# A change to a kernel

A Trainium2 kernel in Tile. Each change is traced through the code before it is run; then its result is given, and at the end why.

## The inputs

From the reference program:

~~~python
D_MODEL = 1024
BATCH = 1
SEQ = 2048
DEPTH = 1
N_META = 16
GRID_W = 64
HEAD_DIM = 64
N_Q_HEADS = 8
N_KV_HEADS = 2
GQA_GROUP = N_Q_HEADS // N_KV_HEADS
ATTN_WIDTH = N_Q_HEADS * HEAD_DIM
KV_WIDTH = N_KV_HEADS * HEAD_DIM
FOURIER_GROUPS = 8
FOURIER_GROUP_DIM = 64
FOURIER_WIDTH = FOURIER_GROUPS * FOURIER_GROUP_DIM
MIX_WIDTH = FOURIER_WIDTH + ATTN_WIDTH
IN_WIDTH = 2 * FOURIER_WIDTH + ATTN_WIDTH + 2 * KV_WIDTH + ATTN_WIDTH
SPLIT_POINTS = (FOURIER_WIDTH, 2 * FOURIER_WIDTH, 2 * FOURIER_WIDTH + ATTN_WIDTH,
                2 * FOURIER_WIDTH + ATTN_WIDTH + KV_WIDTH,
                2 * FOURIER_WIDTH + ATTN_WIDTH + 2 * KV_WIDTH)
Q_BLOCK = 128
ROPE_THETA = 10000.0
AXIS_ROT_DIM = HEAD_DIM // 2
AXIS_N_FREQ = AXIS_ROT_DIM // 2
EPS = 1e-6
CHUNK = 64
QBLK = 128
P_DIM = 256
MLA_HEADS = 8
Q_LORA = 256
KV_LORA = 128
NOPE_D = 64
ROPE_D = 32
V_D = 64
ML_HEADS = 4
ML_HD = 128
ML_W = ML_HEADS * ML_HD
CONV_K = 4
MIX_W = MLA_HEADS * V_D + ML_W
TOP_K = 2
def setup_inputs(seed=0):
    out = dict(first_inputs(seed))
    for name, value in second_inputs(seed + 1).items():
        if name != "x":
            out[name + "_2"] = value
    return out
def setup_inputs(seed=0):
    import zlib
    import numpy as np
    out = dict(_drawn_inputs(seed))
    spreads = {}
    factors = {'b_fmix': 3.063,
     'q_norm_g': 8.0,
     'k_norm_g': 8.0,
     'q_norm_g_2': 5.097,
     'kv_norm_g_2': 4.708,
     'b_igate_2': 64.0,
     'ml_skip_2': 12.637,
     'b_router_group_2': 55.755,
     'b_router_expert_2': 23.401,
     'norm_ple_g_2': 38.911,
     'conv_b_2': 6.967,
     'mh_norm_g_2': 6.497,
     'norm_ffn_g_2': 3.478}
    for name, (base, spread) in spreads.items():
        noise = np.random.default_rng([zlib.crc32(name.encode()), seed]).standard_normal(out[name].shape)
        drawn = base * np.exp(spread * noise) if base else spread * noise
        out[name] = __import__('jax').numpy.asarray(drawn.astype(out[name].dtype))
    for name, factor in factors.items():
        out[name] = (out[name] * factor).astype(out[name].dtype)
    return out
~~~

## The kernel

This version passes the check below. Parts that the changes do not touch are left out, as marked.

~~~python
import itertools
import math
from contextlib import ExitStack
import numpy as np
import concourse.bass as bass
import concourse.tile as tile
from concourse import mybir
from concourse.masks import make_identity
F32 = mybir.dt.float32
F32R = mybir.dt.float32r
BF = mybir.dt.bfloat16
I32 = mybir.dt.int32
# ... lines 13 to 15 left out
PSUM = bass.MemoryType.PSUM
# ... lines 17 to 20 left out
D = 1024
class Env:
    def __init__(self, nc, tc, dram):
        self.nc, self.tc, self.d = nc, tc, dram
        self.side = "left"
    def pool(self, name, bufs, **k):
        k.setdefault("side", self.side)
        return self.tc.tile_pool(name=name, bufs=bufs, reuse_waits="tile", **k)
    def flip(self):
        self.side = "right" if self.side == "left" else "left"
    def beside(self, gen):
        self.flip()
        next(gen)
        self.flip()
# ... lines 35 to 38 left out
    def constants(self, pool):
        nc = self.nc
        self.ident = pool.tile([128, 128], F32, name="ident")
# ... lines 42 to 48 left out
        self.cols = pool.tile([128, 3, 64], F32, name="cols")
# ... lines 50 to 52 left out
def split(e, hi, lo, src, scale=None, eng=None):
    nc = e.nc
    if scale is None:
        nc.scalar.activation(hi, src, AF.Copy)
        (eng or nc.vector).tensor_tensor(lo, src, f32(hi), op=ALU.subtract)
    else:
        nc.scalar.activation(hi, src, AF.Copy, scale=scale)
        nc.vector.scalar_tensor_tensor(lo, src, scale, f32(hi), op0=ALU.mult, op1=ALU.subtract)
# ... lines 61 to 81 left out
    return bass.AP(tensor=ap.tensor, offset=ap.offset, ap=[[0, p], [1, n]])
HEAD = 42
def phase_a(e, beside):
    nc, tc, d = e.nc, e.tc, e.d
    FIN = e.scratch("FIN", [L, 512])
    FG = e.scratch("FG", [512, S])
    AG = e.scratch("AG", [512, S])
# ... lines 89 to 93 left out
    with ExitStack() as st:
        pool = lambda n, b, **k: st.enter_context(e.pool(n, b, **k))
        cst = pool("a_cst", 1)
        wp = pool("a_w", 2)
        ld = pool("a_ld", 2)
# ... lines 99 to 101 left out
        early = st.enter_context(ExitStack())
# ... lines 103 to 106 left out
        gcol = cst.tile([128, 8], F32, name="gcol")
# ... lines 108 to 112 left out
        U = {}
# ... lines 114 to 117 left out
        def prep(t):
            n = NM if t == 16 else 128
            src = d["meta_tokens"] if t == 16 else x[t * 128:(t + 1) * 128, :]
# ... lines 121 to 127 left out
            if t == 16:
                hi, lo = mhi, mlo
            else:
# ... lines 131 to 134 left out
                hi, lo = (u[:, :, c:c + 128] for u in U[t // 4])
# ... lines 136 to 141 left out
        def qk_post(name, p, t, n, r0):
# ... lines 143 to 152 left out
            src = qn
            if t != 16:
# ... lines 155 to 166 left out
                src = t1
            pend.append((name, src, nh, n, r0))
        def qk_store():
            name, src, nh, n, r0 = pend.pop(0)
# ... lines 171 to 182 left out
        for half in range(2):
            toks = list(range(8 * half, 8 * half + 8)) + ([16] if half == 0 else [])
            for ci, (name, c0, cn) in enumerate(chunks):
                whi = wp.tile([128, 8, 512], F32R, name="whi")
                wlo = wp.tile([128, 8, 512], F32R, name="wlo")
                for k in range(8):
                    ws = ld.tile([128, 512], F32, name="ws", bufs=3)
                    nc.sync.dma_start(ws[:, :cn], w_in[k * 128:(k + 1) * 128, c0:c0 + cn])
                    split(e, whi[:, k, :cn], wlo[:, k, :cn], ws[:, :cn], gcol[:, k:k + 1])
                if name in ("fin", "kv", "q"):
                    for i, t in enumerate(toks):
                        n = NM if t == 16 else 128
                        if ci == 0:
                            ahead = toks[i + (2 if half == 0 else 4):][:1]
# ... lines 197 to 200 left out
                        if t == 16:
                            hi, lo = mhi, mlo
                        else:
                            c = (t % 4) * 128
                            hi, lo = (u[:, :, c:c + 128] for u in U[t // 4])
# ... lines 206 to 224 left out
                else:
                    dst = FG if name == "fg" else AG
                    for m in range(4):
                        for q in range(2 * half, 2 * half + 2):
# ... lines 229 to 235 left out
                            hi, lo = U[q]
# ... lines 237 to 243 left out
def rope1_table():
    rows = S // 64
# ... lines 246 to 281 left out
def fourier(e, psum, side):
    nc, d = e.nc, e.d
    FIN = e.scratch("FIN", [L, 512])
    FG = e.scratch("FG", [512, S])
    MIXT = e.scratch("MIXT", [1024, S])
    YD = e.scratch("YD", [22, 48 * 2, 512])
    with ExitStack() as st:
# ... lines 289 to 319 left out
        yield
        wk = pool("b_2", 2)
        for c in range(4):
# ... lines 323 to 325 left out
            for k2 in range(22):
# ... lines 327 to 332 left out
                yield
            frf = fr.rearrange("p r a b -> p r (a b)")
            for q in range(4):
# ... lines 336 to 343 left out
                yield
def phase_c(e, side):
    nc, tc, d = e.nc, e.tc, e.d
    AG = e.scratch("AG", [512, S])
# ... lines 348 to 355 left out
    with ExitStack() as st:
        other = "left" if side == "right" else "right"
        near = lambda n, b, **k: st.enter_context(e.pool(n, b, side=other, **k))
        far = lambda n, b, **k: st.enter_context(e.pool(n, b, side=side, **k))
        qp = [far("c_q0", 1)]
        kp = [far("c_k0", 1)]
        ld = far("c_ld", 1)
        hd = far("c_hd", 3)
        pmx = far("c_pmx", 2, space=PSUM)
        K = {}
        Q = {}
        def load_kv(g):
            kh = kp[g].tile([128, L], F32R, name="kh")
            kl = kp[g].tile([65, L], F32R, name="kl")
            for half in range(2):
                kf = ld.tile([128, L // 2], F32, name="kf")
                c = slice(half * (L // 2), (half + 1) * (L // 2))
# ... lines 373 to 377 left out
            vf = ld.tile([128, 17, 64], F32, name="vf")
# ... lines 379 to 382 left out
            for p, sl in ((128, slice(0, 16)), (NM, slice(16, 17))):
# ... lines 384 to 389 left out
        def load_q(u):
            h, b = divmod(u, NB)
            qf = ld.tile([64, QB], F32, name="qf", bufs=2)
# ... lines 393 to 402 left out
        def max_step(u, s):
# ... lines 404 to 407 left out
            if j < 4:
                nc.tensor.matmul(p, t1[:, i * 128:(i + 1) * 128], kh[:, j * 512:(j + 1) * 512], start=True, stop=True)
                nc.vector.reduce_max(mx[:, i, j:j + 1], p, axis=AX.X)
            else:
                nc.tensor.matmul(p[:, :NM], t1[:, i * 128:(i + 1) * 128], kh[:, S:L], start=True, stop=True)
                nc.vector.reduce_max(mx[:, i, j:j + 1], p[:, :NM], axis=AX.X)
        def max_done(u):
            t1, t2, ag, mx = Q[u]
            m = hd.tile([128, 8], F32, name="m")
            nc.vector.reduce_max(m, mx, axis=AX.X)
            return m
        def max_turn(u, m):
            t2 = Q[u][1]
            p = pmx.tile([128, 512], F32, name="pmx")
            nc.tensor.transpose(p[:8, :128], m, e.ident)
# ... lines 423 to 425 left out
        NU = 8 * NB
        load_kv(0)
        load_q(0)
        yield
        for s in range(40):
            max_step(0, s)
            yield
        max_turn(0, max_done(0))
        yield
        qp.append(far("c_q1", 1))
        beside = fourier(e, lambda: pmx.tile([128, 512], F32, name="pmx"), side)
        kp.append(near("c_k1", 1))
        qp.append(near("c_q2", 1))
# ... lines 439 to 445 left out
        def scores(u, i):
# ... lines 447 to 449 left out
            p = pss.tile([128, QB], F32, name="ps")
            for j in range(QB // 512):
                c = slice(j * 512, (j + 1) * 512)
# ... lines 453 to 455 left out
            nc.scalar.activation(pe[:n], p[:n], AF.Exp, scale=0.125)
# ... lines 457 to 461 left out
        def values(u, i, between):
# ... lines 463 to 467 left out
            for j in range(QB // 512):
                if j:
                    between()
                c = slice(j * 512, (j + 1) * 512)
# ... lines 472 to 474 left out
        def finish(u):
# ... lines 476 to 478 left out
            for j, acc in enumerate(A.pop(u)):
# ... lines 480 to 490 left out
        steps = [(u, i) for u in range(NU) for i in range(17)]
        todo = []
        turn = None
        def next_max(i):
            nonlocal turn
            if todo:
                max_step(*todo.pop(0))
                if not todo:
                    turn = i + 1, u + 1, max_done(u + 1)
        for n, (u, i) in enumerate(steps):
# ... lines 501 to 508 left out
            if n >= LAG:
                values(*steps[n - LAG], lambda: next_max(i))
            if turn and i == turn[0]:
                max_turn(*turn[1:])
                turn = None
            next_max(i)
            if i >= 13 or i % 4 == 3:
                next(beside, None)
                if i >= 14:
                    next(beside, None)
        for n in range(len(steps) - LAG, len(steps)):
            values(*steps[n], lambda: None)
        for _ in beside:
            pass
def load_split(*args, **kw):
    g = split_steps(*args, **kw)
    w = next(g)
# ... lines 526 to 553 stand in the diff
        pool = lambda n, b, **k: st.enter_context(e.pool(name + n, b, **k))
        if not early:
            op, wp = pool("o", 2), pool("w", 1)
        stage = pool("st", 2)
        ld = pool("ld", 2)
        mp = [pool("m0", 1)]
        if early:
            wp = pool("w", 1)
        ps = pool("ps", 2, space=PSUM)
        M = {}
        def load(t):
            mf = ld.tile([128, 8, 128], F32, name="mf")
            nc.sync.dma_start(mf, MIX.rearrange("(k p) s -> p k s", p=128)[:, :, t * 128:(t + 1) * 128])
            M[t] = mf
        def halve(t):
            mh = mp[t > 0].tile([128, 8, 128], F32R, name="mh")
            ml = mp[t > 0].tile([128, 8, 128], F32R, name="ml")
            split(e, mh, ml, M.pop(t))
            return mh, ml
        W = []
        for j in range(2):
            W.append(load_split(e, wp, stage, w, 1024, 512, f"w{j}", c0=j * 512))
            if j == 0:
                load(0)
                first = halve(0)
        load(1)
        if early:
            yield
# ... lines 582 to 584 left out
        mp.append(pool("m1", 2))
        xp = pool("x", 2)
# ... lines 587 to 591 left out
        for t in range(16):
            r = slice(t * 128, (t + 1) * 128)
            if t and t + 1 < 16:
                load(t + 1)
            mh, ml = halve(t) if t else first
            xt = xp.tile([128, D], F32, name="xt")
            nc.sync.dma_start(xt, res[r, :])
            p = ps.tile([128, D], F32, name="p")
            for j, (wh, wl) in enumerate(W):
# ... lines 601 to 606 left out
def phase_d(e):
# ... lines 608 to 621 left out
    yield from project_out(e, MIXT, d["w_out"][0], d["x"][0], d["final_g"], "d_", post, False)
def phase_e(e, then):
# ... lines 624 to 633 left out
    with ExitStack() as st:
        pool = lambda n, b, **k: st.enter_context(e.pool(n, b, **k))
        cst = pool("e_cst", 1)
        ld = pool("e_ld", 3)
# ... lines 638 to 641 left out
        wp = pool("e_w", 1)
        pt = pool("e_pt", 2, space=PSUM)
        pm = pool("e_pm", 3, space=PSUM)
        gcol = cst.tile([128, 8], F32, name="gcol")
        nc.sync.dma_start(gcol, d["norm_mix_g_2"][0].rearrange("(k p) -> p k", p=128))
# ... lines 647 to 652 left out
        for k in range(8):
            ws = ld.tile([128, 512], F32, name="ws")
            rows = w_in[k * 128:(k + 1) * 128]
            nc.sync.dma_start(ws[:, :416], rows[:, :416])
            nc.sync.dma_start(ws[:, 416:NT], rows[:, 1440:1448])
            split(e, th[:, k], tl[:, k], ws[:, :NT], gcol[:, k:k + 1])
        fh, fl = load_split(e, wp, ld, w_in, 1024, 1024, "f", gcol, 416)
        U = {}
        GB = 256
# ... lines 662 to 668 left out
        def prep(g):
            hi = ut.tile([128, 8, GB], F32R, name="uhi")
            lo = ut.tile([128, 8, GB], F32R, name="ulo")
            for i in range(GB // 128):
                t = g * (GB // 128) + i
                xt = ld.tile([128, D], F32, name="xt", bufs=2)
# ... lines 675 to 680 left out
                c = slice(i * 128, (i + 1) * 128)
                for j in range(2):
                    p = pt.tile([128, 4, 128], F32, name="pt")
                    for a in range(4):
                        nc.tensor.transpose(p[:, a, :], xt[:, (4 * j + a) * 128:(4 * j + a + 1) * 128], e.ident)
                    split(e, hi[:, 4 * j:4 * j + 4, c], lo[:, 4 * j:4 * j + 4, c], p)
            U[g] = (hi, lo)
        prep(0)
        pend = []
        def tm_store():
            t, cn = pend.pop(0)
            c = slice(t * 128, (t + 1) * 128)
            pp = pt.tile([128, 4, 128], F32, name="pt")
            for a in range(3):
                nc.tensor.transpose(pp[:, a, :], cn[:, a * 128:(a + 1) * 128], e.ident)
            nc.tensor.transpose(pp[:72, 3, :], cn[:, 384:456], e.ident)
# ... lines 697 to 703 left out
        for g in range(NG):
            if g + 1 < NG:
                prep(g + 1)
            else:
                e.beside(then)
            hi, lo = U.pop(g)
            for i in range(GB // 128):
                t = g * (GB // 128) + i
                c = slice(i * 128, (i + 1) * 128)
                p = pm.tile([128, 512], F32, name="pm")
                for k in range(8):
                    mm3(e, p[:, :NT], (hi[:, k, c], lo[:, k, c]), (th[:, k], tl[:, k]), k == 0, k == 7)
# ... lines 716 to 728 left out
                pend.append((t, cn))
                if len(pend) > 1:
                    tm_store()
            s = slice(g * GB, (g + 1) * GB)
# ... lines 733 to 735 left out
            for m in range(8):
                p = pm.tile([128, 512], F32, name="pm")
                c = slice(m * 128, (m + 1) * 128)
                for k in range(8):
                    mm3(e, p[:, :GB], (fh[:, k, c], fl[:, k, c]), (hi[:, k], lo[:, k]), k == 0, k == 7)
                ev = wk.tile([128, GB], F32, name="ev")
                if m < 4:
                    nc.vector.tensor_copy(xm[:, m, 3:], p[:, :GB])
                    nc.sync.dma_start(XM[c, s], xm[:, m, 3:])
                    nc.scalar.activation(ev, xm[:, m, 0:GB], AF.Identity, scale=taps[:, m, 0:1], bias=taps[:, m, 4:5])
# ... lines 746 to 757 left out
def phase_r(e):
    nc, tc, d = e.nc, e.tc, e.d
    CT = e.scratch("CT", [32, S])
    ST = e.scratch("ST", [32, S])
# ... lines 762 to 766 left out
        nc.sync.dma_start(pos, bass.AP(tensor=d["positions_2"].tensor, offset=d["positions_2"].offset, ap=[[0, 16], [256, 8], [1, 256]]))
# ... lines 768 to 790 left out
def phase_f(e, then):
# ... lines 792 to 796 left out
    ST = e.scratch("ST", [32, S])
# ... lines 798 to 802 left out
    GB = 512
    with ExitStack() as st:
        pool = lambda n, b, **k: st.enter_context(e.pool(n, b, **k))
        wp = pool("f_w", 1)
        wsp = pool("f_ws", 1)
        xp = [pool("f_x0", 1)]
        X = {}
        def load(g):
            c = slice(g * GB, (g + 1) * GB)
            xf = xp[0].tile([128, 3, GB], F32, name="xf")
            nc.sync.dma_start(xf[:, 0:2, :], CQN.rearrange("(k p) s -> p k s", p=128)[:, :, c])
            nc.sync.dma_start(xf[:, 2, :], CKN[:, c])
            xh = xp[g % 2].tile([128, 3, GB], F32R, name="xh")
            xl = xp[g % 2].tile([128, 3, GB], F32R, name="xl")
            split(e, xh, xl, xf)
            X[g] = xh, xl
        wq = [wp.tile([128, 2, 8, 128], F32R, name="wqh"), wp.tile([128, 2, 8, 128], F32R, name="wql")]
        wk_ = [wp.tile([128, 512], F32R, name="wkh"), wp.tile([128, 512], F32R, name="wkl")]
        wv = [wp.tile([128, 512], F32R, name="wvh"), wp.tile([128, 512], F32R, name="wvl")]
        for k in range(2):
            ws = wsp.tile([128, 768], F32, name="ws")
# ... lines 824 to 832 left out
        for k in range(2):
            ws = wsp.tile([128, 768], F32, name="ws")
# ... lines 835 to 843 left out
        ld = pool("f_ld", 2)
        wk = pool("f_wk", 2)
        ps = pool("f_ps", 6, space=PSUM)
        e.stage = ld
        for g in range(S // GB):
# ... lines 849 to 872 left out
            rows = lambda T: T.rearrange("(m p) s -> p m s", p=128)[:, :, c]
# ... lines 874 to 900 left out
def phase_g(e, then):
# ... lines 902 to 910 left out
    NU = 8 * NB
# ... lines 912 to 914 left out
    with ExitStack() as st:
# ... lines 916 to 925 left out
        late, early, neg = mrow[:, 0:128], mrow[:, 128:256], mrow[:, 256:320]
# ... lines 927 to 990 left out
        ld = top("g_ld", 1)
# ... lines 992 to 998 left out
        def max_step(u, s):
            i, k0, n, last = s
# ... lines 1001 to 1020 left out
        def scores(u, i):
            ka, kb, vh, vl = K[u // NB]
            t1, t2, t3, mx = Q[u]
            c0 = first_col(u, i)
            k = slice(i * 128, (i + 1) * 128)
            diag = i * 128 >= (u % NB) * QB
            p = pss.tile([128, QB], F32, name="ps")
# ... lines 1028 to 1043 left out
        def values(u, i):
# ... lines 1045 to 1048 left out
            c0 = first_col(u, i)
# ... lines 1050 to 1065 left out
        LEAD = 22
        REST = 20
        steps = [(u, i) for u in range(NU) for i in range(nkt(u))]
        queue = [(u, s) for u in range(NU) for s in max_steps(u)]
        beside = mlstm(e, top, lambda: pmx.tile([128, 512], F32, name="pmx"), len(steps) + LEAD - REST)
# ... lines 1071 to 1080 left out
        for n in range(-LEAD, len(steps) + LAG):
# ... lines 1082 to 1091 left out
            if beside and next(beside, True):
                beside = None
# ... lines 1094 to 1098 left out
NC = S // CL
def gates(e, pool):
# ... lines 1101 to 1106 left out
    ps = pool("hg_ps", 1, space=PSUM)
# ... lines 1108 to 1164 left out
    nc.scalar.activation(y, cm, AF.Exp, scale=-1.0, bias=mp)
# ... lines 1166 to 1175 left out
def mlstm(e, pool, psum, steps):
# ... lines 1177 to 1185 left out
    xp = pool("h_x", 3)
# ... lines 1187 to 1204 left out
    def load(x):
        ci, h0 = x
        t0 = ci * CL
        xm = xp.tile([128, 2, CL], F32, name="xm")
        xc = xp.tile([128, 2, CL], F32, name="xc")
        for T, w in ((XM, xm), (XC, xc)):
            nc.sync.dma_start(w, T[h0 * 128:(h0 + 2) * 128].rearrange("(h p) s -> p h s", p=128)[:, :, t0:t0 + CL])
        negm = xp.tile([128, 2, CL], F32, name="negm", bufs=2)
        wint = xp.tile([128, 2, CL], F32, name="wint", bufs=2)
        for T, w in ((MR, negm), (WI, wint)):
            nc.sync.dma_start(w, bass.AP(tensor=T.tensor, offset=T.offset + (h0 * NC + ci) * CL, ap=[[0, 128], [NC * CL, 2], [1, CL]]))
        R[x] = (xc, xm, negm, wint)
# ... lines 1217 to 1239 left out
    def turn(x):
        ci, h0 = x
        xc, xm, w, qs, ks, qw = R[x]
        p = pj()
        for i in range(2):
            nc.tensor.matmul(p[:, 0, i], xm[:, i], wm[:, 2, h0 + i, :], start=True, stop=True)
        for i in range(2):
            nc.tensor.transpose(p[:, 1, i], ks[:, i], e.ident)
        v1 = wk.tile([128, 2, 130], F32, name="v1")
        nc.gpsimd.memset(v1[:, :, 128:130], 1.0)
        nc.scalar.activation(v1[:, :, :128], p[:, 0], AF.Copy)
        kw = wk.tile([128, 2, CL], F32, name="kw")
        c = h0 * NC + ci
        ws = e.cols[:, 1, c:c + NC + 1:NC]
        V.tensor_mul(kw, p[:, 1], ws[:, :, None].to_broadcast([128, 2, CL]))
        R[x] = (xc, w, qs, ks, qw, v1, kw)
# ... lines 1256 to 1314 left out
    def gate(x):
# ... lines 1316 to 1318 left out
        for i in range(2):
            nc.tensor.transpose(p[:, 0, i], hm[:, i], e.ident)
# ... lines 1321 to 1326 left out
        r = slice(512 + h0 * 128, 512 + (h0 + 2) * 128)
        nc.sync.dma_start(MIX2[r].rearrange("(h p) s -> p h s", p=128)[:, :, ci * CL:(ci + 1) * CL], o)
    stages = (load, decay, project, turn, weigh, combine, divide, update, spread, norm, gate)
    after = (0, 3, 6, 8, 10, 12, 13, 14, 15, 17, 19)
    items = [(ci, h0) for ci in range(NC) for h0 in (0, 2)]
    plan = {}
    for k, x in enumerate(items):
        for f, a in zip(stages, after):
            plan.setdefault(k * (steps - 21) // len(items) + a, []).append((f, x))
    for n in range(max(plan) + 1):
        for f, x in plan.get(n, []):
            f(x)
        yield
def phase_i(e, route):
# ... lines 1341 to 1347 left out
    def post(wk, sm, pt, gb):
# ... lines 1349 to 1353 left out
        split(e, wr[:, :, :36], wr[:, :, 64:100], wf)
# ... lines 1355 to 1357 left out
        HH, HT = {}, {}
        e.psum = lambda: pt.tile([128, 4, 128], F32, name="pt").rearrange("p a b -> p (a b)")
        def turn(t):
            if t % 2 == 0:
                HT[0] = [wk.tile([128, 8, 256], F32R, name="hT" + n, bufs=1) for n in "hl"]
            h = HH.pop(t)
            c = slice((t % 2) * 128, (t % 2) * 128 + 128)
            for j in range(2):
                p = pt.tile([128, 4, 128], F32, name="pt")
                for i in range(4):
                    k = 4 * j + i
                    nc.tensor.transpose(p[:, i, :], h[:, k * 128:(k + 1) * 128], e.ident)
                split(e, HT[0][0][:, 4 * j:4 * j + 4, c], HT[0][1][:, 4 * j:4 * j + 4, c], p)
        def logits(t):
            hi, lo = HT[0]
            p = pt.tile([128, 4, 128], F32, name="pt").rearrange("p a b -> p (a b)")[:, :256]
            for k in range(8):
                full = lambda: nc.tensor.matmul(p[:100], wr[:, k], hi[:, k], start=k == 0, stop=k == 7)
                part = lambda: nc.tensor.matmul(p[:36], wr[:, k, :36], lo[:, k], start=False, stop=False)
# ... lines 1377 to 1382 left out
        def run(t, r, y):
# ... lines 1384 to 1392 left out
            if t > 0:
                turn(t - 1)
            if t and t % 2 == 0:
                logits(t - 2)
            if t in (1, 8, 16):
                e.beside(route)
        return run
    yield from project_out(e, MIX2, d["w_o_2"][0], X1, d["norm_ffn_g_2"], "i_", post, True)
def phase_j(e, keep):
# ... lines 1402 to 1405 left out
    T = 8
    pers = keep.enter_context(tc.tile_pool(name="pers", bufs=1, side=e.side))
# ... lines 1408 to 1411 left out
    e.tok = pers.tile([128, 2, 32], I32, name="tok")
    e.dst = pers.tile([128, 2, 32], I32, name="dst")
    e.tok2 = pers.tile([128, 16], I32, name="tok2")
    e.cnt = pers.tile([128, 32], F32, name="cnt")
    with ExitStack() as st:
        pool = lambda n, b, **k: st.enter_context(e.pool(n, b, **k))
        sb = pool("j_sb", 1)
        wk = pool("j_wk", 4)
        ps = pool("j_ps", 1, space=PSUM)
        f = lambda name, *shape, dt=F32: sb.tile([128] + list(shape), dt, name=name)
# ... lines 1422 to 1431 left out
        U = f("U", 128, dt=BF)
        nc.gpsimd.memset(U, 1.0)
        nc.gpsimd.affine_select(out=U, in_=U, pattern=[[1, 128]], compare_op=ALU.is_gt, fill=0.0, base=0, channel_multiplier=-1)
        on = f("on", 128, dt=BF)
        nc.gpsimd.memset(on, 1.0)
        def first_max(x, n, name):
            m = f(name + "m", T)
            V.reduce_max(m, x, axis=AX.X)
# ... lines 1440 to 1445 left out
            V.tensor_reduce(i, q, axis=AX.X, op=ALU.min)
# ... lines 1447 to 1452 left out
        pl = [ps.tile([128, 64], F32, name=f"pl{q}") for q in range(2)]
# ... lines 1454 to 1456 left out
        yield
        for half in range(2):
            ht = slice(half * T, (half + 1) * T)
# ... lines 1460 to 1462 left out
            for t in range(T):
                nc.tensor.transpose(p[:, t, :], lt[:36, t * 128:(t + 1) * 128], e.ident[:36, :36])
# ... lines 1465 to 1472 left out
            V.reduce_sum(gs, gx, axis=AX.X)
# ... lines 1474 to 1494 left out
            for s, i in enumerate((i1, i2)):
# ... lines 1496 to 1512 left out
            V.reduce_sum(e.rank[:, ht], pr, axis=AX.X)
# ... lines 1514 to 1521 left out
                    nc.tensor.matmul(pl[j], ro[:, j * 128:(j + 1) * 128], rhs[:, t, s], start=half == 0 and n == 0, stop=half == 1 and n == 2 * T - 1)
            if half == 0:
                yield
        v = f("v", 2, 2, 32)
        for j in range(2):
            V.tensor_copy(v[:, j], pl[j].rearrange("p (q c) -> p q c", q=2))
        list_indices(e, sb, v, e.tok, e.dst)
# ... lines 1529 to 1556 stand in the diff
                q = pm.tile([128, 512], F32, name="q", bufs=2)
# ... lines 1558 to 1566 stand in the diff
    a = sb.tile([128, 2, n], F32, name="li_a")
    z = sb.tile([128, 2, n], F32, name="li_z")
    ti = sb.tile([128, 2, n], I32, name="li_t")
    V.scalar_tensor_tensor(a, v[:, :, 0], 64.0, v[:, :, 1], op0=ALU.mult, op1=ALU.add)
    V.tensor_scalar(z, a, 0.0, 8192.0, op0=ALU.is_equal, op1=ALU.mult)
    V.tensor_scalar(a, a, -1.0, None, op0=ALU.add)
    V.tensor_add(z, z, a)
    V.tensor_copy(dst, z)
    V.tensor_scalar(a, a, 0.0, None, op0=ALU.max)
    V.tensor_copy(ti, a)
    V.tensor_scalar(tok, ti, 1, None, op0=ALU.arith_shift_right)
KW = 2
def phase_k(e, last):
    nc, tc, d = e.nc, e.tc, e.d
    HF = e.scratch("HF", [S, D])
    Y = e.scratch("Y", [2 * S, D])
    with ExitStack() as st:
# ... lines 1584 to 1621 stand in the diff
            nc.gpsimd.indirect_dma_start(out=xr, out_offset=None, in_=HF, in_offset=bass.IndirectOffsetOnAxis(ap=tok, axis=0))
            return xr
        def scatter(y, dst):
            nc.gpsimd.indirect_dma_start(out=Y, out_offset=bass.IndirectOffsetOnAxis(ap=dst, axis=0), in_=y, in_offset=None,
                                         bounds_check=2 * S - 1, oob_is_err=False)
        def turn(xr, hi, lo):
            for j in range(2):
                p = pt.tile([128, 4, 128], F32, name="pt")
                for i in range(4):
                    k = 4 * j + i
                    nc.tensor.transpose(p[:, i, :], xr[:, k * 128:(k + 1) * 128], e.ident)
                split(e, hi(j), lo(j), p)
        def tiles1():
            return [xp.tile([128, 8, 128], F32R, name="x" + h) for h in "hl"]
        def turn1(xr, x):
            turn(xr, lambda j: x[0][:, 4 * j:4 * j + 4], lambda j: x[1][:, 4 * j:4 * j + 4])
        def turn2(xr, x2):
            for j in range(2):
                p = pt.tile([128, 4, 128], F32, name="pt")
                for i in range(4):
                    k = 4 * j + i
                    nc.tensor.transpose(p[:, i, :], xr[:, k * 128:(k + 1) * 128], e.ident)
                pv = p.rearrange("p i (e c) -> p i e c", e=2)
                h, l = (x2[:, 4 * j:4 * j + 4, :, q, :] for q in range(2))
                split(e, h, l, pv)
        def tile_s():
            return op.tile([128, 256], F32, name="sg")
        def hidden(w, x, sg, beside=lambda k: None):
            g = pg.tile([128, 512], F32, name="g1")
            for k in range(8):
                mm3(e, g, (x[0][:, k], x[1][:, k]), (w[0][:, k], w[1][:, k]), k == 0, k == 7)
                beside(k)
            nc.scalar.activation(sg, g[:, :256], AF.Silu)
            nc.vector.tensor_mul(sg, sg, g[:, 256:])
        def both(out, x, hi, lo, start, stop):
            full = lambda: nc.tensor.matmul(out, x.rearrange("p q c -> p (q c)"), hi, start=start, stop=stop)
            part = lambda: nc.tensor.matmul(out[0:64], x[:, 0], lo, start=False, stop=False)
            for f in (part, full) if stop else (full, part):
                f()
        def hidden2(w, x2, i):
            g = pg.tile([128, 512], F32, name="g2")
            for k in range(8):
                both(g, x2[:, k, i], w[0][:, k], w[1][:, k], k == 0, k == 7)
            t = op.tile([64, 512], F32, name="t2", bufs=1)
            nc.scalar.activation(t, g[64:128], AF.Copy)
            nc.vector.tensor_add(t, t, g[0:64])
            sg = op.tile([64, 256], F32, name="sg2")
            nc.scalar.activation(sg, t[:, :256], AF.Silu)
            nc.vector.tensor_mul(sg, sg, t[:, 256:])
            return sg
        def out_a(sg):
            p = pt.tile([128, 4, 128], F32, name="pt")
            for i in range(2):
                nc.tensor.transpose(p[:, i, :], sg[:, i * 128:(i + 1) * 128], e.ident)
            a = [op.tile([128, 2, 128], F32R, name="a" + n) for n in "hl"]
            split(e, a[0], a[1], p[:, 0:2])
            return a
        def out_b(w, a, dst):
            yp = py.tile([128, D], F32, name="py")
            for j in range(2):
                c = slice(j * 512, (j + 1) * 512)
                for k in range(2):
                    mm3(e, yp[:, c], (a[0][:, k], a[1][:, k]), (w[0][:, k, c], w[1][:, k, c]), k == 0, k == 1)
            y = op.tile([128, D], F32, name="y")
            nc.scalar.activation(y[:, :512], yp[:, :512], AF.Copy)
            nc.vector.tensor_copy(y[:, 512:], yp[:, 512:])
            scatter(y, dst)
        def out2_a(sg):
            p = pt.tile([128, 4, 128], F32, name="pt")
            for i in range(2):
                nc.tensor.transpose(p[:, i, :64], sg[:, i * 128:(i + 1) * 128], e.ident[:64, :64])
            a = op.tile([128, 2, 2, 64], F32R, name="a2")
            split(e, a[:, :, 0], a[:, :, 1], p[:, 0:2, :64])
            return a
        def out2_b(w, a, dst):
            yp = py.tile([128, D], F32, name="py")
            for j in range(2):
                c = slice(j * 512, (j + 1) * 512)
                for k in range(2):
                    both(yp[:, c], a[:, k], w[0][:, k, c], w[1][:, k, c], k == 0, k == 1)
            y = op.tile([64, D], F32, name="y2", bufs=1)
            nc.scalar.activation(y, yp[64:128], AF.Copy)
            nc.vector.tensor_add(y, y, yp[0:64])
            scatter(y, dst)
# ... lines 1706 to 1713 stand in the diff
        turn2(gather(e.tok2[:, 0:1], "xr2", 1), x2)
        G = {1: gather(e.tok[:, 0, 1:2], "xr")}
        RT = e.scratch("RT", [256])
        nc.sync.dma_start(RT.rearrange("(o n) -> o n", o=1), e.iota[0:1, :])
        nb = sb.tile([1, 65], I32, name="nb")
        nf = sb.tile([1, 65], F32, name="nf")
        nc.vector.tensor_scalar(nf[:, :32], e.cnt[0:1, :], 63.0, None, op0=ALU.add)
        nc.vector.reduce_max(nf[:, 32:33], nf[:, :32], axis=AX.X)
# ... lines 1722 to 1725 left out
        with tc.If(most > 1):
            with tc.For_i(0, 32) as x:
                n = nc.values_load(nb[0:1, bass.ds(x, 1)], min_val=0, max_val=17)
                with tc.For_i(1, n) as j:
                    xj = sb.tile([128, 2], F32, name="xj")
                    for i, r in enumerate((x, j)):
                        a = RT[bass.ds(r, 1)]
                        nc.sync.dma_start(xj[:, i:i + 1], bass.AP(tensor=a.tensor, offset=a.offset, ap=[[0, 128], [1, 1]]))
# ... lines 1734 to 1742 left out
                    for i in range(32):
                        ro = xp.tile([128, 128], BF, name="ro")
                        nc.vector.tensor_scalar(ro, e.iota[:, :128], rj[:, i:i + 1], None, op0=ALU.is_equal)
                        nc.tensor.matmul(p[:, 0, :2], ro, rhs[:, i], start=i == 0, stop=i == 31)
                    v = sb.tile([128, 2, 2, 1], F32, name="v")
                    nc.vector.tensor_copy(v[:, 0, :, 0], p[:, 0, :2])
                    nc.vector.tensor_copy(v[:, 1, :, 0], p[:, 0, :2])
# ... lines 1750 to 1770 stand in the diff
                if k == TURN and x < 31:
                    turn1(G[x + 1], X[x + 1])
                if k == OUT2 and second:
                    a2.append(out2_a(sg2))
# ... lines 1775 to 1810 stand in the diff
    WT = e.scratch("WT", [S, 2])
    PP = e.scratch("PP", [S, D])
    out = d["out"]
# ... lines 1814 to 1827 stand in the diff
        nc.sync.dma_start(wt, WT.rearrange("(t p) c -> p t c", p=128))
        x0 = pool("l_x0", 1)
        XT, HT = {}, {}
# ... lines 1831 to 1837 stand in the diff
        pt = pool("l_pt", 2, space=PSUM)
        pm = pool("l_pm", 1, space=PSUM)
        def head(t):
            r = slice(t * 128, (t + 1) * 128)
            x = XT.pop(t, None)
            if x is None:
                x = ld.tile([128, D], F32, name="x", bufs=4)
                (nc.gpsimd if t < 4 else nc.sync).dma_start(x, X2[r, :])
            yy = ld.tile([128, 2, D], F32, name="yy")
# ... lines 1847 to 1855 left out
        def turn(t, j):
            x = XT[t][0]
            if j == 0:
                HT[t] = [wk.tile([128, 8, 128], F32R, name=n) for n in ("hh", "hl")]
            hh, hl = HT[t]
            p = pt.tile([128, 4, 128], F32, name="pt")
            for i in range(4):
                k = 4 * j + i
                nc.tensor.transpose(p[:, i, :], x[:, k * 128:(k + 1) * 128], e.ident)
            split(e, hh[:, 4 * j:4 * j + 4], hl[:, 4 * j:4 * j + 4], p)
        for t in range(2):
            head(t)
        for j in range(2):
            turn(0, j)
        for t in range(16):
            r = slice(t * 128, (t + 1) * 128)
            hh, hl = HT.pop(t)
            x, rs = XT.pop(t)
            pp = ld.tile([128, D], F32, name="pp")
            (nc.gpsimd if t < 2 else nc.sync).dma_start(pp, PP[r, :])
            pg = pm.tile([128, D], F32, name="pg", bufs=2)
            for j in range(2):
                if t + 1 < 16:
                    turn(t + 1, j)
                o = slice(j * 512, (j + 1) * 512)
                for k in range(8):
                    mm3(e, pg[:, o], (hh[:, k], hl[:, k]), (wg[0][:, k, o], wg[1][:, k, o]), k == 0, k == 7)
            if t + 2 < 16:
                head(t + 2)
            sg = wk.tile([128, D], F32, name="sg")
            nc.scalar.activation(sg, pg, AF.Sigmoid, scale=rs)
            nc.vector.tensor_mul(sg, sg, pp)
            nc.gpsimd.tensor_tensor(sg, sg, x, op=ALU.add)
            ss = sm.tile([128, 1], F32, name="ss")
            junk = wk.tile([128, D], BF, name="junk", bufs=1)
            nc.scalar.activation(junk, sg, AF.Square, accum_out=ss)
            rstd_pow(e, ss, D)
            nc.vector.scalar_tensor_tensor(sg, sg, ss, gb, op0=ALU.mult, op1=ALU.mult)
            nc.sync.dma_start(out[0, r, :], sg)
LATE = 11
def body(e):
    tc = e.tc
    with tc.tile_pool(name="consts", bufs=1) as cp:
        e.constants(cp)
        e.flip()
        phase_r(e)
        e.flip()
        attention = phase_c(e, "left" if e.side == "right" else "right")
        phase_a(e, attention)
        e.flip()
        for _ in attention:
            pass
        for _ in phase_d(e):
            pass
        e.flip()
        with ExitStack() as st:
            route = phase_j(e, st)
            out = phase_i(e, route)
            latent = phase_g(e, out)
            heads = phase_f(e, latent)
            phase_e(e, heads)
            for rest in (heads, latent, out):
                e.flip()
# ... lines 1919 to 1933 stand in the diff
                pass
            e.flip()
            for _ in last:
                pass
def shape_constants():
    m1, m2, m3 = fourier_tables()
    return {"rope1": rope1_table(), "dft1": m1, "dft2": m2, "dft3": m3,
            "freq": np.repeat(np.array(FREQ, np.float32), 8)[:, None].copy()}
def kernel(**inputs):
# ... lines 1943 to 1946 left out
    for name, a in list(inputs.items()) + list(shape_constants().items()):
        a = np.ascontiguousarray(np.asarray(a))
        arrays["in_" + name] = a
        dram[name] = nc.dram_tensor("in_" + name, list(a.shape), mybir.dt.from_np(a.dtype), kind="ExternalInput").ap()
# ... lines 1951 to 1955 left out
~~~

## The check

Each version is built for the chip and then run in the instruction-level simulator with its race detector on. The run must end, and the outputs must be finite and agree with the reference within bounds. A version can fail by a data race, a semaphore race, a deadlock, NaN or inf, wrong values, a read of memory that it has not written, or a refusal by the build. The simulator fills memory that was never written with NaN and refuses most reads of bytes that still belong to an earlier tile. Tile gives a tile its slot at its first write; tiles of one tag take their slots in the order in which the code first writes them, while other ready work may be reordered; a deadlock over slots is found when the kernel is built.

## Change 1, to the kernel above

~~~diff
--- before.py
+++ after.py
@@ -526,28 +526,35 @@
     for _ in g:
         pass
     return w
-def split_steps(e, pool, stage, src, rows, cols, name, scale=None, c0=0, step=512, bufs=None, stage_name="ws", eng=None, ahead=0):
+def split_steps(e, pool, stage, src, rows, cols, name, scale=None, c0=0, step=512, bufs=None, stage_name="ws", eng=None):
     nc = e.nc
     nk = rows // 128
     hi = pool.tile([128, nk, cols], F32R, name=name + "h")
     lo = pool.tile([128, nk, cols], F32R, name=name + "l")
-    parts = [(k, c, min(step, cols - c)) for c in range(0, cols, step) for k in range(nk)]
-    staged = []
-    def load():
-        k, c, n = parts[len(staged)]
-        ws = stage.tile([128, step], F32, name=stage_name, bufs=bufs)
-        nc.sync.dma_start(ws[:, :n], src[k * 128:(k + 1) * 128, c0 + c:c0 + c + n])
-        staged.append(ws[:, :n])
-    for _ in range(ahead):
-        load()
     yield hi, lo
-    for i, (k, c, n) in enumerate(parts):
-        if len(staged) == i:
-            load()
-        split(e, hi[:, k, c:c + n], lo[:, k, c:c + n], staged[i], None if scale is None else scale[:, k:k + 1], eng)
-        if ahead and len(staged) < len(parts):
-            load()
-        yield
+    for c in range(0, cols, step):
+        n = min(step, cols - c)
+        for k in range(nk):
+            ws = stage.tile([128, step], F32, name=stage_name, bufs=bufs)
+            nc.sync.dma_start(ws[:, :n], src[k * 128:(k + 1) * 128, c0 + c:c0 + c + n])
+            split(e, hi[:, k, c:c + n], lo[:, k, c:c + n], ws[:, :n], None if scale is None else scale[:, k:k + 1], eng)
+            yield
+def load_raw(e, pool, src, rows, cols, name):
+    w = pool.tile([128, rows // 128, cols], F32, name=name)
+    n = max(1, 2048 // cols)
+    for k in range(0, rows // 128, n):
+        e.nc.sync.dma_start(w[:, k:k + n], src.rearrange("(k p) c -> p k c", p=128)[:, k:k + n])
+    return w
+def split_raw(e, pool, raw, name, scale=None, step=512):
+    nk, cols = raw.shape[1:]
+    hi = pool.tile([128, nk, cols], F32R, name=name + "h")
+    lo = pool.tile([128, nk, cols], F32R, name=name + "l")
+    yield hi, lo
+    for c in range(0, cols, step):
+        c = slice(c, c + step)
+        for k in range(nk):
+            split(e, hi[:, k, c], lo[:, k, c], raw[:, k, c], None if scale is None else scale[:, k:k + 1])
+            yield
 def project_out(e, MIX, w, res, g, name, post, early):
     nc, tc, d = e.nc, e.tc, e.d
     with ExitStack() as st:
@@ -1529,28 +1536,35 @@
         V.tensor_copy(e.tok2[0:64], e.tok[0:64, 1, 0:32:2])
         V.tensor_copy(e.tok2[64:128], e.tok[64:128, 1, 1:32:2])
         yield
-def embed(e, tiles, side):
+def load_embed(e, pool, tiles):
+    w = load_raw(e, pool, e.d["w_ple_2"][0], 256, 1024, "wq")
+    x = pool.tile([128, len(tiles), 256], F32, name="xq")
+    e.nc.sync.dma_start(x, e.d["p_2"][0, 0, tiles.start * 128:tiles.stop * 128].rearrange("(t p) c -> p t c", p=128))
+    return w, x
+def embed(e, tiles, loaded, side):
     with ExitStack() as st:
         pool = lambda n, b, **k: st.enter_context(e.pool(n, b, **k))
         nc, d = e.nc, e.d
         PP = e.scratch("PP", [S, D])
         wp = pool("m_w", 1)
-        ld = pool("m_ld", 3)
         wk = pool("m_wk", 2)
         pt = pool("m_pt", 2, space=PSUM, side=side)
         pm = pool("m_pm", 1, space=PSUM, side=side)
-        w = load_split(e, wp, ld, d["w_ple_2"][0], 256, 1024, "wq")
-        yield
-        def tile_of(t):
-            r = slice(t * 128, (t + 1) * 128)
-            x = ld.tile([128, 256], F32, name="x")
-            nc.sync.dma_start(x, d["p_2"][0, 0, r, :])
+        parts = split_raw(e, wp, loaded[0], "wq")
+        w = next(parts)
+        def turn(t):
             p = pt.tile([128, 2, 128], F32, name="pt")
             for i in range(2):
-                nc.tensor.transpose(p[:, i, :], x[:, i * 128:(i + 1) * 128], e.ident)
+                nc.tensor.transpose(p[:, i, :], loaded[1][:, t - tiles.start, i * 128:(i + 1) * 128], e.ident)
             h = wk.tile([128, 2, 128], F32R, name="h")
             l = wk.tile([128, 2, 128], F32R, name="l")
             split(e, h, l, p)
+            return h, l
+        x = turn(tiles[0])
+        for _ in parts:
+            pass
+        for t in tiles:
+            (h, l), x = x, turn(t + 1) if t + 1 in tiles else None
             y = wk.tile([128, D], F32, name="y")
             for j in range(2):
                 o = slice(j * 512, (j + 1) * 512)
@@ -1558,9 +1572,8 @@
                 for k in range(2):
                     mm3(e, q, (h[:, k], l[:, k]), (w[0][:, k, o], w[1][:, k, o]), k == 0, k == 1)
                 nc.scalar.activation(y[:, o], q, AF.Copy)
-            nc.sync.dma_start(PP[r, :], y)
-        for t in tiles:
-            tile_of(t)
+            nc.sync.dma_start(PP[t * 128:(t + 1) * 128, :], y)
+            yield
 def list_indices(e, sb, v, tok, dst):
     V = e.nc.vector
     n = v.shape[3]
@@ -1584,38 +1597,38 @@
         pool = lambda n, b, **k: st.enter_context(e.pool(n, b, **k))
         early = st.enter_context(ExitStack())
         far = lambda n, b: st.enter_context(e.pool(n, b, side="left" if e.side == "right" else "right"))
-        slots = [(early.enter_context(e.pool("k_w0", 1)), far("k_d0", 1))]
-        stg = early.enter_context(e.pool("k_st", 10))
-        slots.append((far("k_w1", 1), far("k_d1", 1)))
+        slots = [early.enter_context(e.pool("k_w0", 1)), far("k_w1", 1)]
+        W, WD = ([[p.tile([128, k, c], F32R, name=n + h + str(i)) for h in "hl"] for i, p in enumerate(ps)]
+                 for n, k, c, ps in (("g", 8, 512, slots), ("d", 2, 1024, slots[1:] * 2)))
+        stg = early.enter_context(e.pool("k_sg", 4))
+        std = far("k_sd", 1)
         op = far("k_y", 2)
         xp = far("k_x", 2)
         sb = far("k_sb", 1)
         pt = pool("k_pt", 2, space=PSUM)
         pg = pool("k_pg", 1, space=PSUM)
         py = pool("k_py", 2, space=PSUM)
-        def stage(x, late=None):
-            w = []
-            for name, k, c in (("w_gate_e_2", 4, 256), ("w_up_e_2", 4, 256), ("w_down_e_2", 1, 1024)):
-                for h in range(2):
-                    s = late[h] if late and k == 1 else stg.tile([128, k, c], F32, name="s")
-                    nc.sync.dma_start(s, x(d[name][0]).rearrange("(k p) c -> p k c", p=128)[:, h * k:(h + 1) * k])
-                    w.append(s)
-            return w
-        def tiles(slot, which):
-            shape = ([128, 8, 512], [128, 2, 1024])[which]
-            return [slots[slot][which].tile(shape, F32R, name="gd"[which] + h) for h in "hl"]
+        def load_in(x):
+            s = [stg.tile([128, 8, 256], F32, name="sg") for _ in range(2)]
+            for to, name in zip(s, ("w_gate_e_2", "w_up_e_2")):
+                nc.sync.dma_start(to, x(d[name][0]).rearrange("(k p) c -> p k c", p=128))
+            return s
+        def load_down(x):
+            s = std.tile([128, 2, 1024], F32, name="sd")
+            nc.sync.dma_start(s, x(d["w_down_e_2"][0]).rearrange("(k p) c -> p k c", p=128))
+            return s
         def split_in(w, s):
             for i in range(2):
+                c = slice(i * 256, i * 256 + 256)
                 for k in range(0, 8, KW):
-                    c, f = slice(i * 256, i * 256 + 256), s[2 * i + k // 4][:, k % 4:k % 4 + KW]
                     k = slice(k, k + KW)
-                    split(e, w[0][:, k, c], w[1][:, k, c], f)
+                    split(e, w[0][:, k, c], w[1][:, k, c], s[i][:, k])
                     yield
         def split_down(w, s):
             for k in range(2):
                 for c in range(0, 1024, 512):
                     c = slice(c, c + 512)
-                    split(e, w[0][:, k, c], w[1][:, k, c], s[4 + k][:, 0, c], eng=nc.gpsimd)
+                    split(e, w[0][:, k, c], w[1][:, k, c], s[:, k, c], eng=nc.gpsimd)
                     yield
         def gather(tok, name, bufs=2):
             xr = xp.tile([128, D], F32, name=name, bufs=bufs)
@@ -1706,8 +1719,8 @@
         def all_of(g):
             for _ in g:
                 pass
-        ST = {0: stage(lambda t: t[0])}
-        W, WD, SG = {0: tiles(0, 0)}, {}, {}
+        SG = {}
+        ST, SD = {x: load_in(lambda t: t[x]) for x in range(2)}, {}
         all_of(split_in(W[0], ST[0]))
         X, x2 = {0: tiles1()}, xp.tile([128, 8, 2, 2, 64], F32R, name="x2", bufs=1)
         turn1(gather(e.tok[:, 0, 0:1], "xr"), X[0])
@@ -1750,21 +1763,21 @@
                     tok = sb.tile([128, 2, 1], I32, name="tok")
                     dst = sb.tile([128, 2, 1], I32, name="dst")
                     list_indices(e, sb, v, tok, dst)
-                    sj = stage(lambda t: t[bass.ds(x, 1)].rearrange("o r c -> (o r) c"))
-                    wj, dj, tj, gj = tiles(1, 0), tiles(1, 1), tiles1(), tile_s()
-                    all_of(split_in(wj, sj))
-                    all_of(split_down(dj, sj))
+                    this = lambda t: t[bass.ds(x, 1)].rearrange("o r c -> (o r) c")
+                    all_of(split_in(W[1], load_in(this)))
+                    all_of(split_down(WD[1], load_down(this)))
+                    tj, gj = tiles1(), tile_s()
                     turn1(gather(tok[:, 0], "xr"), tj)
-                    hidden(wj, tj, gj)
-                    out_b(dj, out_a(gj), dst[:, 0])
+                    hidden(W[1], tj, gj)
+                    out_b(WD[1], out_a(gj), dst[:, 0])
         def block(x, second):
-            steps = itertools.chain(split_down(WD[x], ST[x]), split_in(W[x + 1], ST[x + 1]) if x < 31 else ())
+            steps = itertools.chain(split_down(WD[x % 2], SD[x]), split_in(W[(x + 1) % 2], ST[x + 1]) if x < 31 else ())
             parts = lambda n: [next(steps, None) for _ in range(n)]
             if x:
                 a = out_a(SG[x - 1])
             parts(2)
             if second:
-                sg2 = hidden2(W[x], x2, x % 2)
+                sg2 = hidden2(W[x % 2], x2, x % 2)
                 parts(2)
             a2 = []
             def beside(k):
@@ -1775,36 +1788,35 @@
                 if k == TURN2 and x % 2 == 1 and x < 31:
                     turn2(G2[x // 2 + 1], x2)
                 parts(1)
-            hidden(W[x], X[x], SG[x], beside)
+            hidden(W[x % 2], X[x], SG[x], beside)
             if x:
-                out_b(WD[x - 1], a, e.dst[:, 0, x - 1:x])
+                out_b(WD[(x - 1) % 2], a, e.dst[:, 0, x - 1:x])
             parts(16)
             if second:
-                out2_b(WD[x], a2[0], e.dst[0:64, 1, x:x + 1])
+                out2_b(WD[x % 2], a2[0], e.dst[0:64, 1, x:x + 1])
             if x == 31:
-                out_b(WD[x], out_a(SG[x]), e.dst[:, 0, x:x + 1])
+                out_b(WD[x % 2], out_a(SG[x]), e.dst[:, 0, x:x + 1])
         G2 = {}
         for x in range(32):
+            SD[x] = load_down(lambda t: t[x])
+            if x + 2 < 32:
+                ST[x + 2] = load_in(lambda t: t[x + 2])
+                G[x + 2] = gather(e.tok[:, 0, x + 2:x + 3], "xr")
+                if x % 2 == 0:
+                    G2[x // 2 + 1] = gather(e.tok2[:, x // 2 + 1:x // 2 + 2], "xr2", 1)
             if x < 31:
-                late = [xp.tile([128, 1, D], F32, name=n, bufs=b) for n, b in (("xr", 2), ("xr2", 1))] if x == 30 else None
-                ST[x + 1] = stage(lambda t: t[x + 1], late)
-                W[x + 1], X[x + 1] = tiles((x + 1) % 2, 0), tiles1()
+                X[x + 1] = tiles1()
             else:
                 early.close()
                 next(last)
-            if x + 2 < 32:
-                G[x + 2] = gather(e.tok[:, 0, x + 2:x + 3], "xr")
-                if x % 2 == 0:
-                    G2[x // 2 + 1] = gather(e.tok2[:, x // 2 + 1:x // 2 + 2], "xr2", 1)
-            WD[x], SG[x] = tiles(x % 2, 1), tile_s()
+            SG[x] = tile_s()
             n = nc.values_load(nb[0:1, 33 + x:34 + x], min_val=0, max_val=33)
             with tc.If(n > 1) as full:
                 block(x, True)
             with full.Else():
                 block(x, False)
 TURN, OUT2, TURN2 = 2, 6, 4
-AHEAD = 4
-def phase_l(e):
+def phase_l(e, tiles):
     nc, tc, d = e.nc, e.tc, e.d
     X2 = e.scratch("X2", [S, D])
     Y = e.scratch("Y", [2 * S, D])
@@ -1814,14 +1826,11 @@
     with ExitStack() as st:
         pool = lambda n, b, **k: st.enter_context(e.pool(n, b, **k))
         wp = pool("l_w", 1)
-        stg = pool("l_st", AHEAD)
+        e.late = load_embed(e, wp, tiles)
         gcol = wp.tile([128, 8], F32, name="gcol")
         nc.sync.dma_start(gcol, d["norm_ple_g_2"][0].rearrange("(k p) -> p k", p=128))
-        parts = split_steps(e, wp, stg, d["w_ple_gate_2"][0], 1024, 1024, "wg", gcol, ahead=AHEAD)
-        wg = next(parts)
+        raw = load_raw(e, wp, d["w_ple_gate_2"][0], 1024, 1024, "wg")
         yield
-        for _ in parts:
-            pass
         gb = wp.tile([128, D], F32, name="gb")
         nc.sync.dma_start(gb, bcast_row(d["final_norm_g_2"], 128, D))
         wt = wp.tile([128, 16, 2], F32, name="wt")
@@ -1831,7 +1840,10 @@
         for t in range(2):
             XT[t] = x0.tile([128, D], F32, name=f"x{t}")
             nc.sync.dma_start(XT[t], X2[t * 128:(t + 1) * 128, :])
-        yield
+        parts = split_raw(e, pool("l_s", 1), raw, "wg", gcol)
+        wg = next(parts)
+        for _ in parts:
+            yield
         ld = pool("l_ld", 2)
         wk = pool("l_wk", 2)
         sm = pool("l_sm", 4)
@@ -1919,15 +1931,18 @@
                 for _ in rest:
                     pass
             e.flip()
-            for _ in embed(e, range(0, LATE), "right"):
-                pass
+            with e.pool("m_ld", 1) as ld:
+                for _ in embed(e, range(0, LATE), load_embed(e, ld, range(0, LATE)), "right"):
+                    pass
             for _ in route:
                 pass
             e.flip()
-            last = phase_l(e)
+            last = phase_l(e, range(LATE, 16))
             phase_k(e, last)
-            rest = embed(e, range(LATE, 16), "left")
-            e.beside(rest)
+            e.flip()
+            rest = embed(e, range(LATE, 16), e.late, "left")
+            next(rest)
+            e.flip()
             next(last)
             e.flip()
             for _ in rest:
~~~

### Trace

1. The diff, in order.
 - `split_steps` loses `ahead`; it stages, splits and yields per part.
 - New `load_raw` and `split_raw`: one raw F32 tile, then hi/lo F32R tiles in another pool.
 - `load_embed` and `embed`: the input comes from `loaded`; tags wq, xq, wqh, wql, h, l, y; a yield per token tile.
 - `phase_k` pools: k_w0, k_w1, k_sg (4 slots), k_sd (1 slot); fixed lists `W`, `WD`.
 - `load_in`, `load_down`, `split_in`, `split_down` reindexed.
 - Startup loads ST[0] and ST[1]; the overflow loop uses W[1] and WD[1]; `block` indexes modulo 2.
 - Main loop: SD[x] and ST[x+2] loads; `late` is gone.
 - `phase_l` loads `e.late` and a raw wg, and splits in pool l_s.
 - `body`: pool m_ld, and `e.beside(rest)` written out as `e.flip()` and `next(rest)`.

2. `split_steps`. The part order is c outer, k inner, as `parts` had it. `ahead=` was passed only by the removed line in `phase_l` among the printed calls, and `AHEAD` by the same place. Closed for printed callers.

3. `load_raw` coverage. For wq, rows 256 and cols 1024 give n = 2, so one DMA covers k 0:2. For wg, k = 0, 2, 4, 6 with n = 2 covers 0:8. In `split_raw`, `raw.shape[1:]` is (2, 1024) or (8, 1024); c becomes slices 0:512 and 512:1024, so 4 or 16 splits cover every element. Source and both outputs are in SBUF, on ScalarE and VectorE, all starting at partition 0, so VectorE's two SBUF inputs share a quadrant.

4. Construction of `W, WD`. The generator gives two items. For "g" the pools are [k_w0, k_w1]: gh0, gl0 in k_w0 and gh1, gl1 in k_w1. For "d", `slots[1:] * 2` is [k_w1, k_w1], names dh0, dl0, dh1, dl1. Would two tiles of one tag share a slot in a one-buffer pool? The `str(i)` in the name keeps the tags distinct. Closed.

5. Space in `phase_k`. Old: w0 32, d0 16, st 10 x 4 = 40, w1 32, d1 16, total 136 KiB. New: k_w0 32, k_w1 32 + 32 = 64, k_sg 4 x 8 = 32, k_sd 8, total 136 KiB. The other tags are unchanged, so the peak is the same.

6. Startup and k_sg slots. ST[0] takes two slots, ST[1] the other two. `all_of(split_in(W[0], ST[0]))` is the last read of ST[0]. Inside `tc.If(most > 1)`, `load_in(this)` needs two slots while ST[1] stays live until block(0). Does it deadlock? No: ST[0]'s slots have no reader left, and the loop body asks for only two. At x = 0, ST[2] follows the loop pair, whose last read is inside the loop. The dict comprehension's `lambda t: t[x]` is called at once inside `load_in`, so x is right.

7. Overflow loop data. W[1] and WD[1] are written by `split_in` and `split_down`, then read by `hidden` and `out_b`. Could that harm data for block 0? Block 0 reads W[0], writes WD[0] with `split_down(WD[0], SD[0])`, and writes W[1] from ST[1]; WD[1] is rewritten in block 1. Nothing precious sits in either during the loop. Across iterations, the full barrier of the loop's back edge orders reads before rewrites. WD[1] and W[1] may be first written inside a conditional; they are used afterwards, so they outlive it. How the builder treats a first write inside a `For_i` is not printed, so this leaves a small doubt. The k_sd slot passes from the loop's tile to SD[0], with the reads done in the loop.

8. Main loop, x = 0. SD[0] is loaded, then ST[2], G[2] and G2[1]. X[1] is allocated. `xr` has 2 slots: G[1] is live, and G[2] takes the slot of an already turned gather. `xr2` has one slot: the first was read by `turn2` at startup, so G2[1] is free to load. Block 0: `split_down` 4 parts, `split_in` 8 parts; `parts(2)`, optional `parts(2)`, eight `parts(1)`, `parts(16)` consume all 12.

9. Middle trip, x = 5. SD[5] waits for SD[4]'s split in block 4. ST[7] takes ST[5]'s slots, read in block 4; ST[6] is live in the other two. Block 5 splits SD[5] into WD[1] and ST[6] into W[0], runs `hidden` on W[1], and `out_b(WD[0])` for expert 4. WD[1] last held expert 3, read by `out_b(WD[1])` in block 4. W[0] last held expert 4, read by block 4's `hidden`. `hidden2` reads W[1], filled in block 4; `out2_b(WD[1])` stands after `parts(16)`. No buffer is overwritten before its last read in program order, and Tile tracks these accesses.

10. Last trips. ST[31] and G[31] are loaded at x = 29. Block 30 fills W[1] from ST[31]. At x = 31 `early.close()` gives back k_w0 and k_sg. Is either read later? Block 31 uses W[1], WD[1], WD[0] and SD[31], all in k_w1 or k_sd, and its chain has `()` for `split_in`. Only W[0] lives in k_w0, last read in block 30. Closed by `slots[1:] * 2`, which puts both down buffers outside `early`.

11. Shapes. `s[i][:, k]` with a slice of 2 is [128, 2, 256], like `w[0][:, k, c]`. `s[:, k, c]` is [128, 512]. GpSimd reads and writes SBUF only in `split_down`. The DMAs are 128 partitions with 1 KiB or 4 KiB runs; descriptor counts per engine are far below the 65,535 that the Trainium skill's DMA page gives as the limit.

12. `phase_l` first part. l_w holds wq 8192, xq 5 x 1024 = 5120, gcol 32, wg 32768, gb 4096, wt 128: 50336 bytes, against 65536 freed by `early`. It fits beside the far pools.

13. `phase_l` total: 50336 + x0 8192 + l_s 65536 + l_ld (16384 + 16384 + 8192 = 40960) + l_wk (16384 + 8192 + 2048 = 26624) = 191648 bytes, plus l_sm and any tile in the omitted part of `head`. `phase_k` shows k_y at 24 KiB and k_x at 36.5 KiB, so its printed pools without k_sb make 196.5 KiB = 201216 bytes with the same constants, and that peak is unchanged. On these sums the final phase is 9568 bytes lower before unseen tiles. Growth of about 37 KiB therefore closes on the printed lines, the omitted `head` lines being the one open amount.

14. `embed`. `turn(11)` reads xq index 0; the last, 15, reads index 4 of 5. For the first call, indices 0 to 10 of 11. `(h, l), x = x, turn(t + 1) if ... else None` holds two h and two l at once with wk's 2 slots; `turn(t+2)` comes after the matmuls of t. Does `mm3` read unsplit weights? `for _ in parts: pass` comes before the token loop. PP rows 0 to 15 are all stored.

15. Who writes `e.late`? `load_embed` in `phase_l`'s first segment, run at x = 31, before `next(rest)`. Its pool closes only when `last` ends, after `rest` is exhausted.

16. Pool sides. l_w is on phase k's side. After `phase_k` closes, the flip puts m_w and m_wk on the other side; the flip back puts l_x0 and l_s on the first. A further flip precedes the exhaustion of `rest`, whose pools close on the other side, and then l_ld follows on the first. Stack order holds on both. PSUM: embed's pools are on "left" after phase k's have closed, and close before l_pt opens. The first embed adds m_ld with 19 KiB, less the old 9 KiB; small, total not formable.

17. Weighing. No step produced a fault. The riskiest new access is the fixed W/WD reuse around `early.close()`, closed by WD living wholly in k_w1 and by block 31 using W[1]. Remaining doubt lies in the first write of W[1] inside the dynamic loop and the unseen tiles of `head`. A pass is forecast.

Verdict before the run: it passes the check (chance of passing: 82 in 100).

### Result

The version passed the check.

## Why change 1 passed

A near version deadlocked:

~~~text
DeadlockException: Deadlock detected!
Tile xr2_29756 (needed by I-29759, InstDMACopy from kernel.py::1635) is waiting for a slot of tag 'xr2' (without tag= or offset=, a tile's tag is its name) of pool 'k_x' (bufs=1); all of that tag's slots are held by xr2_29268.
Tile xr_29470 (needed by I-29473, InstDMACopy from kernel.py::1635) is waiting for a slot of tag 'xr' (without tag= or offset=, a tile's tag is its name) of pool 'k_x' (bufs=2); all of that tag's slots are held by xr_28965, xr_29264.
[cut]
~~~

From that version to this one:

~~~diff
--- before.py
+++ after.py
@@ -1599,5 +1599,5 @@
         far = lambda n, b: st.enter_context(e.pool(n, b, side="left" if e.side == "right" else "right"))
         slots = [early.enter_context(e.pool("k_w0", 1)), far("k_w1", 1)]
-        W, WD = ([[p.tile([128, k, c], F32R, name=n + h) for h in "hl"] for p in ps]
+        W, WD = ([[p.tile([128, k, c], F32R, name=n + h + str(i)) for h in "hl"] for i, p in enumerate(ps)]
                  for n, k, c, ps in (("g", 8, 512, slots), ("d", 2, 1024, slots[1:] * 2)))
         stg = early.enter_context(e.pool("k_sg", 4))
~~~

The easiest place to break is the down buffers. `slots[1:] * 2` puts both `WD[0]` and `WD[1]` in pool `k_w1`, whose bufs is 1, and both live through the expert loop. `name=n + h + str(i)` gives them tags `dh0`, `dl0`, `dh1`, `dl1`, so each has its own slot.

With `name=n + h` both pairs carry tags `dh` and `dl` and must share one slot each. The deciding rule, that without `tag=` or `offset=` a tile's tag is its name, is in the message. The slot goes to the first written: `split_down(WD[1], ...)` in the overflow loop. `WD[1]` is read until `out_b(WD[x % 2], ...)` at x = 31, so `split_down(WD[0], SD[0])` in block 0 can never start.

The printed message shows only the consequence: gathers wait for `xr` and `xr2` slots in `k_x`. Likely `xr_28965` and `xr_29264` are `G[1]` and `G[2]`, `xr2_29268` is `G2[1]`, and `xr_29470` and `xr2_29756` are `G[3]` and `G2[2]`, all held up because block 0 does not proceed. The lines about `k_w1` are not in the printed part, but the one-line difference fixes the cause.

Reuse then holds: block x writes `WD[x % 2]` after block x - 1 read expert x - 2 from it, and `early.close()` frees only `W[0]` in `k_w0` and the staging pool `k_sg`; `k_sd` stays open.

On a chip. No chip run of this version is shown, and a pass in the simulator leaves that open.

The trace in hindsight. Step 4 decided it: it asked whether two tiles of one tag share a slot in a one-buffer pool and closed that with `str(i)`. It did not follow what the shared tag would cause; the near version shows that. Steps 9 and 10 carry the reuse and the close of `early`. The sums recount: 136 KiB before and after in step 5, 50336 in step 12, 191648 against 201216 in step 13, a gap of 9568.

The result settles, for the build, step 7's doubt about a first write of `W[1]` and `WD[1]` inside the `For_i`, and step 13's about the left-out `head` lines. Steps 13 and 16 rested partly on such lines, as did step 14 on the unprinted body of `mm3`.

To carry over. When per-iteration tiles become fixed tiles built in a comprehension, check that any two that are live together in a one-buffer pool, without `tag=`, `offset=` or a `bufs=` of their own, carry different names, since the name is then the tag and the tag owns the slot.
